# A change to a kernel

A Trainium2 kernel in raw Bass. Each change is traced through the code before it is run; then its result is given, and at the end why.

## The inputs

From the reference program:

~~~python
D_MODEL = 1024
BATCH = 1
SEQ = 2048
DEPTH = 1
EPS = 1e-6
HEAD_DIM = 64
GLA_HEADS = 4
GLA_DK = 48
GLA_DV = 96
GLA_WIDTH = GLA_HEADS * GLA_DV
GLA_GATE_RANK = 16
GLA_GATE_TEMP = 16.0
GLA_CHUNK = 64
LRU_WIDTH = 256
LRU_BLOCKS = 8
LRU_BLOCK = LRU_WIDTH // LRU_BLOCKS
LRU_C = 8.0
LRU_CONV = 4
SWA_HEADS = 6
SWA_WIDTH = SWA_HEADS * HEAD_DIM
DILATED_PATTERNS = ((128, 1), (512, 4), (2048, 16))
SWA_BLOCK = 128
ROPE_THETA = 500000.0
ROPE_DIM = HEAD_DIM // 4
MIX_WIDTH = GLA_WIDTH + LRU_WIDTH + SWA_WIDTH
FFN_DIM = 2816
FFN_CONV = 3
IN_SPLITS = (GLA_HEADS * GLA_DK, GLA_HEADS * GLA_DK, GLA_WIDTH, GLA_WIDTH, GLA_GATE_RANK,
             LRU_WIDTH, LRU_WIDTH, SWA_WIDTH, SWA_WIDTH, SWA_WIDTH)
IN_COLS = sum(IN_SPLITS)
kernel_name = 'hymba_style_gla_rglru_dilated_swa_trunk'
_drawn_inputs = setup_inputs
def setup_inputs(seed: int = 0) -> dict:
    key = jax.random.key(seed)
    ks = jax.random.split(key, 22)
    a0 = jax.random.uniform(ks[12], (DEPTH, LRU_WIDTH), jnp.float32, minval=0.9, maxval=0.999)
    a_base = a0 ** (1.0 / LRU_C)
    lru_lambda = jnp.log(a_base) - jnp.log1p(-a_base)
    return {
        'x': jax.random.normal(ks[0], (BATCH, SEQ, D_MODEL), jnp.float32),
        'norm_mix': _gain(ks[1], (DEPTH, D_MODEL)),
        'w_in': _normal(ks[2], (DEPTH, D_MODEL, IN_COLS), D_MODEL ** -0.5),
        'gla_w_gate': _normal(ks[3], (DEPTH, GLA_GATE_RANK, GLA_HEADS * GLA_DK), GLA_GATE_RANK ** -0.5),
        'gla_b_gate': _normal(ks[4], (DEPTH, GLA_HEADS * GLA_DK), 0.1),
        'gla_norm': _gain(ks[5], (DEPTH, GLA_DV)),
        'lru_conv_w': _normal(ks[6], (DEPTH, LRU_CONV, LRU_WIDTH), LRU_CONV ** -0.5),
        'lru_conv_b': _normal(ks[7], (DEPTH, LRU_WIDTH), 0.02),
        'lru_w_a': _normal(ks[8], (DEPTH, LRU_BLOCKS, LRU_BLOCK, LRU_BLOCK), LRU_BLOCK ** -0.5),
        'lru_b_a': _normal(ks[9], (DEPTH, LRU_WIDTH), 0.1),
        'lru_w_x': _normal(ks[10], (DEPTH, LRU_BLOCKS, LRU_BLOCK, LRU_BLOCK), LRU_BLOCK ** -0.5),
        'lru_b_x': _normal(ks[11], (DEPTH, LRU_WIDTH), 0.1),
        'lru_lambda': lru_lambda,
        'lru_norm': _gain(ks[13], (DEPTH, LRU_WIDTH)),
        'swa_norm': _gain(ks[14], (DEPTH, SWA_WIDTH)),
        'w_out': _normal(ks[15], (DEPTH, MIX_WIDTH, D_MODEL), MIX_WIDTH ** -0.5),
        'norm_ffn': _gain(ks[16], (DEPTH, D_MODEL)),
        'ffn_w_up': _normal(ks[17], (DEPTH, D_MODEL, 2 * FFN_DIM), D_MODEL ** -0.5),
        'ffn_conv_w': _normal(ks[18], (DEPTH, FFN_CONV, 2 * FFN_DIM), FFN_CONV ** -0.5),
        'ffn_conv_b': _normal(ks[19], (DEPTH, 2 * FFN_DIM), 0.02),
        'ffn_w_down': _normal(ks[20], (DEPTH, FFN_DIM, D_MODEL), FFN_DIM ** -0.5),
        'norm_final': _gain(ks[21], (D_MODEL,)),
    }
def setup_inputs(seed=0):
    import zlib
    import numpy as np
    out = dict(_drawn_inputs(seed))
    spreads = {}
    factors = {'gla_b_gate': 4.209, 'lru_b_a': 5.98, 'lru_b_x': 4.622, 'ffn_conv_b': 4.633}
    for name, (base, spread) in spreads.items():
        noise = np.random.default_rng([zlib.crc32(name.encode()), seed]).standard_normal(out[name].shape)
        drawn = base * np.exp(spread * noise) if base else spread * noise
        out[name] = __import__('jax').numpy.asarray(drawn.astype(out[name].dtype))
    for name, factor in factors.items():
        out[name] = (out[name] * factor).astype(out[name].dtype)
    return out
~~~

## The kernel

This version passes the check below. Parts that the changes do not touch are left out, as marked.

~~~python
from contextlib import ExitStack
import numpy as np
import concourse.bass as bass
from concourse import mybir
F32 = mybir.dt.float32
F32R = mybir.dt.float32r
BF16 = mybir.dt.bfloat16
ALU = mybir.AluOpType
ACT = mybir.ActivationFunctionType
AX = mybir.AxisListType
P = 128
D = 1024
KT = D // P
S = 2048
NB = 512
BLOCKS = S // NB
# ... lines 17 to 45 left out
def product(pe, out, w_hi, w_lo, x_hi, x_lo, x_ready=None):
# ... lines 47 to 50 left out
        pe.matmul(out, w_hi[k], x_hi[k], start=(k == 0), stop=False)
        pe.matmul(out, w_hi[k], x_lo[k], start=False, stop=False)
# ... lines 53 to 58 left out
        def sb(name, shape, dt=F32):
            return ctx.enter_context(nc.sbuf_tensor(name, shape, dt))
        def sem(name):
            used.append(nc.alloc_semaphore(name))
            return used[-1]
        x_hi = sb("ip_x_hi", [P, KT, S], F32R)
        x_lo = sb("ip_x_lo", [P, KT, S], F32R)
        w_hi = sb("ip_w_hi", [P, 2, KT, P], F32R)
        w_lo = sb("ip_w_lo", [P, 2, KT, P], F32R)
        w_raw = sb("ip_w_raw", [P, KT, P])
        staged = sb("ip_staged", [P, 2, NB])
        rstd = sb("ip_rstd", [P, S])
        MAP = 62464
        sb("front_map", [P, MAP // 4])
        gain = sb("ip_gain", [P, KT])
        ones = sb("ip_ones", [P, P])
        eps = sb("ip_eps", [P, 1])
        def placed(name, shape, offset, dt=F32):
            return nc.alloc_sbuf_tensor_at(name, shape, dt, offset=FRONT_ORIGIN + offset)
        x_in = placed("ip_x_in", [P, 2, KT, NB], 0)
        squares = placed("ip_squares", [P, 3, NB], 32768)
        total = placed("ip_total", [P, 2, 2, NB], 38912)
# ... lines 81 to 107 left out
        root = placed("lr_root", [P, LT, NB], 32768)
# ... lines 109 to 124 left out
        banks = [ctx.enter_context(nc.psum_tensor(f"ip_bank{i}", [P, NB], F32)) for i in range(8)]
# ... lines 126 to 133 left out
        square_ready = sem("ip_square_ready")
# ... lines 135 to 137 left out
        rstd_ready = sem("ip_rstd_ready")
        w_loaded = sem("ip_w_loaded")
        w_scaled = sem("ip_w_scaled")
        w_hi_ready = sem("ip_w_hi_ready")
        w_ready = sem("ip_w_ready")
        product_done = sem("ip_product_done")
        bank_free = sem("ip_bank_free")
        curved = sem("ip_curved")
        stored = [sem(f"ip_stored{i}") for i in range(2)]
# ... lines 147 to 214 left out
        def blk(b):
            return slice(b * NB, (b + 1) * NB)
# ... lines 217 to 852 left out
            def sum_squares(b):
                for odd in range(2):
                    pe.wait_ge(added[odd], KT // 2 * (b + 1))
                if b >= 2:
                    pe.wait_ge(bank_free, 8 + b - 1)
                elif b:
                    pe.wait_ge(std_ready, 1)
                for odd in range(2):
                    ins = pe.matmul(banks[SUM_BANK[b]][:, :], ones[:, :], total[:, b % 2, odd, :], start=(odd == 0),
                                    stop=(odd == 1))
                ins.then_inc(sum_done, 1)
# ... lines 864 to 978 left out
CW = HEADS * HD
# ... lines 980 to 991 left out
def dilated_attention(nc, proj_t, masks, ident, ident_bf, swa_gain, v_scratch, o_scratch, mix_t, w_down, s_t):
    with ExitStack() as ctx:
        used = []
        ctx.callback(free_semaphores, nc, used)
        def sb(name, shape, dt=F32):
            return ctx.enter_context(nc.sbuf_tensor("at_" + name, shape, dt))
        def sem(name):
            used.append(nc.alloc_semaphore("at_" + name))
            return used[-1]
# ... lines 1001 to 1004 left out
        gain = sb("gain", [P, GROUPS])
        eps = sb("eps", [P, 1])
# ... lines 1007 to 1017 left out
        squares = sb("squares", [P, CW])
# ... lines 1019 to 1022 left out
        def bank(name, n=1):
            return ctx.enter_context(nc.psum_tensor("at_" + name, [P, n * NB], F32))
# ... lines 1025 to 1058 left out
        stored = [sem(f"stored{i}") for i in range(2)]
# ... lines 1060 to 1063 left out
        rstd_ready = sem("rstd_ready")
# ... lines 1065 to 1070 left out
        def blk(b):
            return slice(b * NB, (b + 1) * NB)
# ... lines 1073 to 1549 left out
        lo = slice(head * HD, head * HD + rot // 2)
        hi = slice(head * HD + rot // 2, head * HD + rot)
# ... lines 1552 to 1565 left out
OUT_SLABS = KT // 2
HALVES = 2
HALF = S // HALVES
HB = HALF // NB
TAPS = 3
OC = KT // 2
# ... lines 1572 to 1579 stand in the diff
        def sb(name, shape, dt=F32):
            return ctx.enter_context(nc.sbuf_tensor("op_" + name, shape, dt))
# ... lines 1582 to 1601 stand in the diff
# ... lines 1602 to 1605 left out
        w_hi_ready = sem("w_hi_ready")
        w_ready = sem("w_ready")
        mix_loaded = [sem(f"mix_loaded{i}") for i in range(RING)]
        mix_hi_ready = sem("mix_hi_ready")
        mix_ready = sem("mix_ready")
        x_loaded = [sem(f"x_loaded{i}") for i in range(2)]
        product_done = sem("product_done")
        added = sem("added")
        square_ready = sem("square_ready")
        summed = sem("summed")
# ... lines 1616 to 1628 stand in the diff
        def _(sp):
# ... lines 1630 to 1637 left out
            def load_mix(b):
                for k in range(KT):
# ... lines 1640 to 1642 left out
                    if n >= RING:
# ... lines 1644 to 1655 stand in the diff
# ... lines 1656 to 1661 left out
            sp.dma_start(gain[:, :], norm_gain).then_inc(gain_in, 16)
            load_mix(1)
# ... lines 1664 to 1685 stand in the diff
                act.wait_ge(first_loaded, 16)
                act.activation(w_hi[:, :, 0:P], w_raw[:, 0, :, 0:P], ACT.Copy).then_inc(first_hi_ready, 1)
# ... lines 1688 to 1691 left out
            def high(b, ks):
                if b >= 2 and ks[0] == 0:
                    act.wait_ge(product_done, KT * (b - 1))
# ... lines 1695 to 1701 stand in the diff
                    act.wait_ge(added, n + 1)
# ... lines 1703 to 1708 stand in the diff
                act.wait_ge(std_ready, b + 1)
                act.activation(rstd[:, blk(b)], rstd[:, blk(b)], ACT.Exp, scale=-0.5).then_inc(rstd_ready, 1)
# ... lines 1711 to 1718 left out
            for b in range(BLOCKS):
                if b + 1 < BLOCKS:
                    high(b + 1, range(KT // 2))
                if b:
                    root(b - 1)
# ... lines 1724 to 1735 stand in the diff
                        ins = pool.tensor_tensor(total[:, b % 2, :], total[:, b % 2, :], squares[:, n % 2, :], ALU.add)
# ... lines 1737 to 1742 left out
        def _(dve):
# ... lines 1744 to 1748 left out
            def weights_low(n):
# ... lines 1750 to 1752 left out
                dve.tensor_tensor(w_lo[:, :, at], w_raw[:, n % 2, :, skip:], w_hi[:, :, at].bitcast(F32), ALU.subtract).then_inc(w_ready, 1)
# ... lines 1754 to 1760 stand in the diff
# ... lines 1761 to 1766 left out
            def norm(b, k):
                if b == 0 and k == 0:
# ... lines 1769 to 1775 stand in the diff
                first, second = xs[0], xs[1]
                if o == T1:
# ... lines 1778 to 1789 left out
                else:
                    if k == 0:
                        dve.wait_ge(h_stored[B10], 16)
# ... lines 1793 to 1798 stand in the diff
# ... lines 1799 to 1801 left out
# ... lines 1802 to 1814 stand in the diff
            def sum_squares(b):
                pe.wait_ge(summed, KT * (b + 1))
                if b:
                    pe.wait_ge(std_ready, b)
                pe.matmul(sum_bank[:, :], ones[:, :], total[:, b % 2, :], start=True, stop=True).then_inc(sum_done, 1)
            for b in range(BLOCKS):
                if b:
                    pe.wait_ge(mix_ready, KT * (b + 1))
                for m in range(KT):
# ... lines 1824 to 1830 left out
# ... lines 1831 to 1846 stand in the diff
        def sb(name, shape, dt=F32):
            return ctx.enter_context(nc.sbuf_tensor("ff_" + name, shape, dt))
# ... lines 1849 to 1855 stand in the diff
        MAP = 14 * TILE + RING * SLOT + 2 * 8192 + 4096 + 3 * 2048 + U_BYTES + 8192 + 8192 + 3 * 2048
# ... lines 1857 to 1887 stand in the diff
        ones = sb("ones", [P, P])
        eps = sb("eps", [P, 1])
        banks = [ctx.enter_context(nc.psum_tensor(f"ff_bank{i}", [P, NB], F32)) for i in range(8)]
        out_rstd = rstd[:, 0:HALF]
        total = rstd[:, HALF:S]
        consts_in = sem("consts_in")
# ... lines 1894 to 1907 stand in the diff
        product_done = sem("product_done")
# ... lines 1909 to 1923 left out
        d_hi_ready = sem("d_hi_ready")
        d_lo_ready = sem("d_lo_ready")
        down_done = sem("down_done")
# ... lines 1927 to 1930 left out
        square_ready = sem("square_ready")
# ... lines 1932 to 1935 left out
        rstd_ready = sem("rstd_ready")
# ... lines 1937 to 1940 left out
        DOWN = [("A11", "B11", 0, True), ("A12", "B21", 0, False), ("S2", "T2", 1, True), ("S1", "T1", 0, True),
                ("S3", "T3", 1, False), ("S4", "B22", 0, False), ("A22", "T4", 1, False)]
# ... lines 1943 to 1960 left out
        def slot(half, m):
            return (m + 5 * half) % RING
        def raw_number(half, n):
# ... lines 1964 to 1970 stand in the diff
            return slot(half, 3 + 2 * (n % 4))
# ... lines 1972 to 1983 left out
        def blk(b):
            return slice(b * NB, (b + 1) * NB)
# ... lines 1986 to 1988 left out
        def source(half, m):
            name, g = ORDER[m]
            if name in ("S1", "S2"):
                return s12[:, int(name[1]) - 1, :]
            return raw[:, g % 2, RAW_AT[name], :]
        NORM = [(B00, B00, 0, 0), (T3, "B01", 0, 1), (B11, B11, 1, 1), (B10, B10, 1, 0)]
# ... lines 1995 to 1999 left out
        def _(sp):
            def load_piece(half, i):
                at, _, kappa, b = NORM[i // KH]
# ... lines 2003 to 2010 stand in the diff
                    before, h = (g - 2, half) if g >= 2 else (g - 2 + PAIRS, half - 1)
# ... lines 2012 to 2021 stand in the diff
            def store_t(half, g):
                i, I = g // 2, KP * half + g // 2
# ... lines 2024 to 2056 left out
            def load_x(half, i):
# ... lines 2058 to 2066 left out
                sp.dma_start(x_of[b][:, k, :], x2_t[:, k, in_half(half, b)]).then_inc(x_in[2 * b + k // OC], 16)
            def store_out(half, b):
# ... lines 2069 to 2084 stand in the diff
                        store_out(0, 0)
# ... lines 2086 to 2109 left out
        def _(pool):
            def combine_b(o):
                for k in range(KH):
# ... lines 2113 to 2123 left out
                    else:
                        ins = pool.tensor_tensor(b_raw[:, T3, k, :], b_raw[:, B11, k, :], b_raw[:, T3, k, :], ALU.subtract)
                    ins.then_inc(t_ready, 1)
# ... lines 2127 to 2134 stand in the diff
                pool.tensor_tensor(s12[:, 0, :], raw[:, g % 2, 2, :], raw[:, g % 2, 3, :], ALU.add).then_inc(s_ready, 1)
                pool.wait_ge(s_ready, 4 * G + 1)
                if G:
                    pool.wait_ge(w_lo_ready, use_at(h, "S2", before) + 1)
                pool.tensor_tensor(s12[:, 1, :], s12[:, 0, :], raw[:, g % 2, 0, :], ALU.subtract).then_inc(s_ready, 1)
                pool.tensor_tensor(raw[:, g % 2, 2, :], raw[:, g % 2, 0, :], raw[:, g % 2, 2, :], ALU.subtract).then_inc(s_ready, 1)
# ... lines 2141 to 2180 left out
            def totals(half, ts):
                for t in ts:
# ... lines 2183 to 2185 left out
                    if t in (0, OC):
                        if half:
                            pool.wait_ge(sum_done, HB)
                        else:
                            pool.wait_ge(normed, 4 * KH)
                        pool.tensor_copy(total[:, blk(b)], squares[:, t % 2, :]).then_inc(totalled, 1)
# ... lines 2192 to 2201 stand in the diff
                    if half == 0 and g:
# ... lines 2203 to 2233 left out
        def _(act):
            def high_b(half, i):
# ... lines 2236 to 2238 left out
                elif o in NORM_AT:
                    if o == B11:
                        act.wait_ge(d_lo_ready, 2 * RAW_FIVE)
# ... lines 2242 to 2255 stand in the diff
                    act.wait_ge(product_done, USES * half + m - RING + 1)
                elif half:
                    j = slot(half, m)
                    if j < 3:
# ... lines 2260 to 2266 stand in the diff
                if G:
# ... lines 2268 to 2271 left out
            def tap(half, g, a):
                G = PAIRS * half + g
# ... lines 2274 to 2279 stand in the diff
                    I = G // 2
# ... lines 2281 to 2295 left out
            def high_step(half, n):
                N = STEPS * half + n
                act.wait_ge(d_in[raw_number(half, n)], 32 * loads_of(half, n))
                if n >= 4:
                    act.wait_ge(down_done, OC * (N - 3))
# ... lines 2301 to 2307 stand in the diff
                    act.wait_ge(down_done, down_count(half, KP - 1, o))
                    act.activation(e_down[:, o, :], banks[o][:, :], ACT.Copy).then_inc(e_down_ready, 1)
            def square(half, t):
# ... lines 2311 to 2314 left out
                    act.wait_ge(tail_summed, t - 3 * OC - 1)
# ... lines 2316 to 2321 stand in the diff
                    act.wait_ge(tail_summed, OC)
                else:
                    act.wait_ge(sum_done, n)
                act.activation(out_rstd[:, blk(b)], banks[SUM[b]][:, :], ACT.Ln, bias=eps[:, :], scale=1.0 / D).then_inc(std_ready, 1)
                act.wait_ge(std_ready, n)
# ... lines 2327 to 2345 stand in the diff
                    def high_next(i):
# ... lines 2347 to 2401 left out
        def _(dve):
            dve.memset(ones[:, :], 1.0).then_inc(consts_ready, 1)
            dve.memset(eps[:, :], EPS).then_inc(consts_ready, 1)
            def norm_b(i):
                slot, _, kappa, b = NORM[i // KH]
# ... lines 2407 to 2412 stand in the diff
                                         op0=ALU.mult, op1=ALU.mult).then_inc(normed, 1)
            def low_b(half, i):
                o, k = HI[i // KH], i % KH
                dve.wait_ge(b_hi_ready, 28 * half + 4 * HI_AT[o] + k + 1)
# ... lines 2417 to 2428 stand in the diff
                a, b = ((0, 0), (1, 1), (1, 0), (0, 1))[q]
# ... lines 2430 to 2467 left out
            def low_step(half, n):
# ... lines 2469 to 2475 stand in the diff
                at_start = OC * GROUPS_OF_DRAINS * half
# ... lines 2477 to 2485 left out
            def scale_out(half, b, tiles):
                dve.wait_ge(rstd_ready, HB * half + (1 if b else 2))
                for o in tiles:
                    at = x_of[b][:, o, :]
                    dve.scalar_tensor_tensor(out=at, in0=at, scalar=gain[:, 1, o:o + 1], in1=out_rstd[:, blk(b)],
# ... lines 2491 to 2503 stand in the diff
                    ahead = [LEAD + 7 * g + i for i in range(7)] if g + 1 < PAIRS else []
# ... lines 2505 to 2550 left out
        def _(pe):
            pe.wait_ge(consts_ready, 2)
            def multiply(half, m):
# ... lines 2554 to 2576 left out
                for k in range(KH):
# ... lines 2578 to 2584 stand in the diff
                N = STEPS * half + n
                q, i = divmod(n, KP)
                fresh = DOWN[q][3]
# ... lines 2588 to 2590 left out
                for o in range(OC):
# ... lines 2592 to 2597 left out
# ... lines 2598 to 2605 stand in the diff
                pe.matmul(banks[SUM[b]][:, :], ones[:, :], total[:, blk(b)], start=True, stop=True).then_inc(sum_done, 1)
# ... lines 2607 to 2612 stand in the diff
                    if n == 70:
# ... lines 2614 to 2628 left out
def program(nc, t, out_t):
# ... lines 2630 to 2632 left out
    mix_t = nc.dram_tensor("mix_t", [KT, P, S], F32, kind="Internal").ap()
    x2_t = nc.dram_tensor("x2_t", [P, KT, S], F32, kind="Internal").ap()
    h_t = nc.dram_tensor("h_t", [7, P, KH, NB], F32, kind="Internal").ap()
# ... lines 2636 to 2650 stand in the diff
# ... lines 2651 to 2684 left out
    conv = np.concatenate([a["ffn_conv_w"][0], a["ffn_conv_b"]])
# ... lines 2686 to 2691 left out
    out_t = nc.dram_tensor("out_t", [P, KT, S], F32, kind="ExternalOutput").ap()
# ... lines 2693 to 2695 left out
~~~

## The check

Each version is built for the chip and then run in the instruction-level simulator with its race detector on. The run must end, and the outputs must be finite and agree with the reference within bounds. A version can fail by a data race, a semaphore race, a deadlock, NaN or inf, wrong values, a read of memory that it has not written, or a refusal by the build. The simulator fills memory that was never written with NaN and refuses most reads of bytes that still belong to an earlier tile.

## Change 1, to the kernel above

~~~diff
--- before.py
+++ after.py
@@ -1572,8 +1572,12 @@
 KP = PAIRS // 2
 KH = KT // 2
 FFN_ORIGIN = 9344
+RING_SLOTS = 11
+AT_RING, AT_S, AT_B_HI, AT_RAW, AT_B_LO = 86048, 131104, 135200, 143392, 159776
+OP_SQUARES, OP_TOTAL, OP_MIX_EVEN, OP_W_RAW, OP_MIX_IN = 84000, 88096, 159776, 192544, 208928
 B00, T1, T2, B10, T3, T4, B11 = range(7)
-def output_projection(nc, mix_t, x_t, w_slabs, norm_gain, rstd, x2_t, h_t, origin):
+def output_projection(nc, mix_t, x_t, w_slabs, norm_gain, rstd, x2_t, h_t, origin,
+                      x2_stored, h_in, slab_in, slabs, h_raw, h_lo, h_hi, slab, slab_sums, slot, squares, total):
     with ExitStack() as ctx:
         used = []
         ctx.callback(free_semaphores, nc, used)
@@ -1582,20 +1586,23 @@
         def sem(name):
             used.append(nc.alloc_semaphore("op_" + name))
             return used[-1]
-        w_raw = sb("w_raw", [P, 2, KT, 2 * P])
-        x_third = nc.alloc_sbuf_tensor_at("op_x_third", [P, KT, NB], F32, offset=origin)
-        w_hi = sb("w_hi", [P, KT, D], F32R)
-        w_lo = sb("w_lo", [P, KT, D], F32R)
+        sb("map", [P, 217120 // 4])
+        def placed(name, shape, offset, dt=F32):
+            return nc.alloc_sbuf_tensor_at("op_" + name, shape, dt, offset=origin + offset)
         RING = 4
-        mix_in = sb("mix_in", [P, RING, NB])
-        mix_hi = sb("mix_hi", [P, 2, KT, NB], F32R)
-        mix_lo = sb("mix_lo", [P, 2, KT, NB], F32R)
-        x = sb("x", [P, 2, KT, NB])
-        squares = sb("squares", [P, 2, NB])
-        total = sb("total", [P, 2, NB])
-        ones = sb("ones", [P, P])
-        eps = sb("eps", [P, 1])
-        gain = sb("gain", [P, KT])
+        w_hi = placed("w_hi", [P, KT, D], 0, F32R)
+        w_lo = placed("w_lo", [P, KT, D], 32768, F32R)
+        x_first = placed("x_first", [P, KT, NB], 67616)
+        mix_odd = [placed(f"mix_odd_{name}", [P, KT, NB], 92192 + 16384 * i, F32R) for i, name in enumerate(("hi", "lo"))]
+        ones = placed("ones", [P, P], 124960)
+        eps = placed("eps", [P, 1], 125472)
+        gain = placed("gain", [P, KT], 125504)
+        x_second = placed("x_second", [P, KT, NB], 127008)
+        x_third = placed("x_third", [P, KT, NB], 143392)
+        mix_even = [placed(f"mix_even_{name}", [P, KT, NB], OP_MIX_EVEN + 16384 * i, F32R) for i, name in enumerate(("hi", "lo"))]
+        mix_hi, mix_lo = (mix_even[0], mix_odd[0]), (mix_even[1], mix_odd[1])
+        w_raw = placed("w_raw", [P, 2, KT, 2 * P], OP_W_RAW)
+        mix_in = placed("mix_in", [P, RING, NB], OP_MIX_IN)
         banks = [ctx.enter_context(nc.psum_tensor(f"op_bank{i}", [P, NB], F32)) for i in range(4)]
         sum_bank = ctx.enter_context(nc.psum_tensor("op_sum_bank", [P, NB], F32))
         consts_ready = sem("consts_ready")
@@ -1616,13 +1623,14 @@
         sum_done = sem("sum_done")
         std_ready = sem("std_ready")
         rstd_ready = sem("rstd_ready")
-        stored = sem("stored")
         gain_in = sem("gain_in")
         normed = sem("normed")
         t_ready = sem("t_ready")
+        slab_summed = sem("slab_summed")
+        h_hi_ready = sem("h_hi_ready")
         h_stored = [sem(f"h_stored{o}") for o in range(7)]
         block = ctx.enter_context(nc.Block())
-        xs = [x[:, 0, :, :], x[:, 1, :, :], x_third[:, :, :], x[:, 0, :, :]]
+        xs = [x_first[:, :, :], x_second[:, :, :], x_third[:, :, :], x_first[:, :, :]]
         def blk(b):
             return slice(b * NB, (b + 1) * NB)
         @block.sync
@@ -1644,12 +1652,23 @@
                         sp.wait_ge(mix_ready, n - RING + 1)
                     sp.dma_start(mix_in[:, n % RING, :], mix_t[k, :, blk(b)]).then_inc(mix_loaded[n % RING], 16)
             def load_x(b):
-                if b == 2:
-                    sp.wait_ge(w_ready, OUT_SLABS)
                 if b == 3:
                     sp.wait_ge(h_stored[T1], 16)
                     sp.wait_ge(h_stored[T4], 16)
                 sp.dma_start(xs[b], x_t[:, :, blk(b)]).then_inc(x_loaded[b % 2], 16)
+            def load_first_of_ffn():
+                sp.wait_ge(product_done, KT * 3)
+                for o in (B00, T1, T2, B10, T3, T4, B11):
+                    sp.wait_ge(h_stored[o], 16)
+                    if o == T3:
+                        sp.wait_ge(w_ready, OUT_SLABS)
+                    if o == B11:
+                        sp.wait_ge(mix_ready, KT * BLOCKS)
+                    sp.dma_start(h_raw[:, o, :, :], h_t[o]).then_inc(h_in[o], 16)
+                sp.wait_ge(x2_stored, 16 * 3)
+                sp.wait_ge(square_ready, KT * 3)
+                for g in range(2):
+                    sp.dma_start(slab[:, g, :, :], slabs[g]).then_inc(slab_in[g], 16)
             def store_h(o, at, done, count):
                 sp.wait_ge(done, count)
                 sp.dma_start(h_t[o], at).then_inc(h_stored[o], 16)
@@ -1664,22 +1683,21 @@
             load_x(2)
             for b in range(BLOCKS):
                 sp.wait_ge(added, KT * (b + 1))
-                sp.dma_start(x2_t[:, :, blk(b)], xs[b]).then_inc(stored, 16)
+                sp.dma_start(x2_t[:, :, blk(b)], xs[b]).then_inc(x2_stored, 16)
                 if b == 0:
                     load_mix(2)
                 if b == 1:
-                    store_h(B00, x[:, 0, 0:KH, :], normed, KH)
-                    store_h(B10, x[:, 0, KH:, :], normed, KT)
+                    store_h(B00, xs[0][:, 0:KH, :], normed, KH)
+                    store_h(B10, xs[0][:, KH:, :], normed, KT)
                     load_mix(3)
-                    store_h(B11, x[:, 1, KH:, :], normed, 2 * KT)
-                    store_h(T1, x[:, 0, 0:KH, :], t_ready, KH)
-                    store_h(T3, x[:, 1, 0:KH, :], t_ready, 2 * KH)
-                    store_h(T2, x[:, 1, KH:, :], t_ready, 3 * KH)
-                    store_h(T4, x[:, 0, KH:, :], t_ready, 4 * KH)
+                    store_h(B11, xs[1][:, KH:, :], normed, 2 * KT)
+                    store_h(T1, xs[0][:, 0:KH, :], t_ready, KH)
+                    store_h(T3, xs[1][:, 0:KH, :], t_ready, 2 * KH)
+                    store_h(T2, xs[1][:, KH:, :], t_ready, 3 * KH)
+                    store_h(T4, xs[0][:, KH:, :], t_ready, 4 * KH)
                     load_x(3)
-            sp.wait_ge(stored, 16 * BLOCKS)
-            for o in range(7):
-                sp.wait_ge(h_stored[o], 16)
+                if b == 2:
+                    load_first_of_ffn()
         @block.scalar
         def _(act):
             def first_high():
@@ -1695,7 +1713,7 @@
                 for k in ks:
                     n = KT * b + k
                     act.wait_ge(mix_loaded[n % RING], 16 * (n // RING + 1))
-                    act.activation(mix_hi[:, b % 2, k, :], mix_in[:, n % RING, :], ACT.Copy).then_inc(mix_hi_ready, 1)
+                    act.activation(mix_hi[b % 2][:, k, :], mix_in[:, n % RING, :], ACT.Copy).then_inc(mix_hi_ready, 1)
             def square(b):
                 for k in range(KT):
                     n = KT * b + k
@@ -1703,6 +1721,14 @@
                     if n >= 2:
                         act.wait_ge(summed, n - 1)
                     act.activation(squares[:, n % 2, :], xs[b][:, k, :], ACT.Square).then_inc(square_ready, 1)
+                    if b == BLOCKS - 1 and k == 4:
+                        high_first_of_ffn()
+            def high_first_of_ffn():
+                act.wait_ge(h_in[B00], 16)
+                for i in range(KH):
+                    act.activation(h_hi[:, i, :], h_raw[:, B00, i, :], ACT.Copy).then_inc(h_hi_ready, 1)
+                act.wait_ge(slab_in[0], 16)
+                act.activation(slot[:, 0, :], slab[:, 0, 0, :], ACT.Copy).then_inc(h_hi_ready, 1)
             def root(b):
                 act.wait_ge(sum_done, b + 1)
                 act.activation(rstd[:, blk(b)], sum_bank[:, :], ACT.Ln, bias=eps[:, :], scale=1.0 / D).then_inc(std_ready, 1)
@@ -1724,12 +1750,19 @@
                 if b + 1 < BLOCKS:
                     high(b + 1, range(KT // 2, KT))
                 square(b)
-            root(BLOCKS - 1)
         @block.gpsimd
         def _(pool):
+            def sums_of_first_slab():
+                pool.wait_ge(slab_in[0], 16)
+                pool.tensor_tensor(slab_sums[:, 0, :], slab[:, 0, 2, :], slab[:, 0, 3, :], ALU.add).then_inc(slab_summed, 1)
+                pool.wait_ge(slab_summed, 1)
+                pool.tensor_tensor(slab_sums[:, 1, :], slab_sums[:, 0, :], slab[:, 0, 0, :], ALU.subtract)
+                pool.tensor_tensor(slab[:, 0, 2, :], slab[:, 0, 0, :], slab[:, 0, 2, :], ALU.subtract)
             for b in range(BLOCKS):
-                for k in range(KT):
+                for k in range(KT if b + 1 < BLOCKS else KT - 1):
                     n = KT * b + k
+                    if n == KT * BLOCKS - 3:
+                        sums_of_first_slab()
                     pool.wait_ge(square_ready, n + 1)
                     if k:
                         pool.wait_ge(summed, n)
@@ -1754,7 +1787,7 @@
             def low(b, k):
                 n = KT * b + k
                 dve.wait_ge(mix_hi_ready, n + 1)
-                dve.tensor_tensor(mix_lo[:, b % 2, k, :], mix_in[:, n % RING, :], mix_hi[:, b % 2, k, :].bitcast(F32),
+                dve.tensor_tensor(mix_lo[b % 2][:, k, :], mix_in[:, n % RING, :], mix_hi[b % 2][:, k, :].bitcast(F32),
                                   ALU.subtract).then_inc(mix_ready, 1)
             first_low()
             low(0, 0)
@@ -1769,7 +1802,7 @@
                     dve.wait_ge(gain_in, 16)
                 if k == 0:
                     dve.wait_ge(rstd_ready, b + 1)
-                    dve.wait_ge(stored, 16 * (b + 1))
+                    dve.wait_ge(x2_stored, 16 * (b + 1))
                 dve.scalar_tensor_tensor(out=xs[b][:, k, :], in0=xs[b][:, k, :], scalar=gain[:, k:k + 1], in1=rstd[:, blk(b)],
                                          op0=ALU.mult, op1=ALU.mult).then_inc(normed, 1)
             def combine(o, k):
@@ -1793,6 +1826,12 @@
                     dve.wait_ge(t_ready, 2 * KH + k + 1)
                     ins = dve.tensor_tensor(first[:, KH + k, :], first[:, KH + k, :], second[:, KH + k, :], ALU.subtract)
                 ins.then_inc(t_ready, 1)
+            def low_first_of_ffn():
+                for i in range(KH):
+                    dve.wait_ge(h_hi_ready, i + 1)
+                    dve.tensor_tensor(h_lo[:, B00, i, :], h_raw[:, B00, i, :], h_hi[:, i, :].bitcast(F32), ALU.subtract)
+                dve.wait_ge(h_hi_ready, KH + 1)
+                dve.tensor_tensor(slot[:, 1, :], slab[:, 0, 0, :], slot[:, 0, :].bitcast(F32), ALU.subtract)
             for b in range(BLOCKS):
                 dve.wait_ge(x_loaded[b % 2], 16 * (b // 2 + 1))
                 for m in range(KT):
@@ -1802,13 +1841,14 @@
                     dve.wait_ge(product_done, n + 1)
                     at = xs[b][:, m, :]
                     dve.tensor_tensor(at, banks[n % 4][:, :], at, ALU.add).then_inc(added, 1)
+                    if b == BLOCKS - 1 and m == 5:
+                        low_first_of_ffn()
                     if b in (1, 2) and m in (3, 4):
                         for k in range(KH * (m - 3), KH * (m - 2)):
                             norm(b - 1, k)
                     if b == 2 and m in (4, 5, 6, 7):
                         for k in range(KH):
                             combine((T1, T3, T2, T4)[m - 4], k)
-            dve.wait_ge(rstd_ready, BLOCKS)
         @block.tensor
         def _(pe):
             pe.wait_ge(consts_ready, 2)
@@ -1831,16 +1871,16 @@
                     cols = slice(m * P, (m + 1) * P)
                     product(pe, banks[n % 4][:, :],
                             [w_hi[:, k, cols] for k in range(KT)], [w_lo[:, k, cols] for k in range(KT)],
-                            [mix_hi[:, b % 2, k, :] for k in range(KT)], [mix_lo[:, b % 2, k, :] for k in range(KT)],
+                            [mix_hi[b % 2][:, k, :] for k in range(KT)], [mix_lo[b % 2][:, k, :] for k in range(KT)],
                             (mix_ready,) if n == 0 else None).then_inc(product_done, 1)
                     if b and m == 0:
                         sum_squares(b - 1)
-            sum_squares(BLOCKS - 1)
 def three_passes(pe, out, w_hi, w_lo, x_hi, x_lo, first, last, resumed=False):
     pe.matmul(out, w_hi, x_hi, start=first, stop=False, skip_group_check=resumed)
     pe.matmul(out, w_hi, x_lo, start=False, stop=False, skip_group_check=resumed)
     return pe.matmul(out, w_lo, x_hi, start=False, stop=last, skip_group_check=resumed)
-def conv_ffn(nc, x2_t, h_t, slabs, w_down, conv, gains, rstd, a_t, s_t, t_t, out_t, origin):
+def conv_ffn(nc, x2_t, h_t, slabs, w_down, conv, gains, rstd, a_t, s_t, t_t, out_t, origin, x2_stored, h_in, slab_in,
+             b_raw, b_lo, b_hi_first, raw, s12, ring_first, op_squares, op_total):
     with ExitStack() as ctx:
         used = []
         ctx.callback(free_semaphores, nc, used)
@@ -1849,7 +1889,7 @@
         def sem(name):
             used.append(nc.alloc_semaphore("ff_" + name))
             return used[-1]
-        RING = 11
+        RING = RING_SLOTS
         SLOT = 2 * KH * P * 4
         TILE = KH * NB * 4
         U_BYTES = 2 * (TAPS - 1 + HALF) * 4 + 16
@@ -1857,31 +1897,23 @@
         sb("map", [P, MAP // 4])
         def placed(name, shape, offset, dt=F32):
             return nc.alloc_sbuf_tensor_at("ff_" + name, shape, dt, offset=origin + offset)
-        at_b_lo = 7 * TILE
-        at_ring = 14 * TILE
-        at_raw = at_ring + RING * SLOT
-        at_s = at_raw + 2 * 8192
-        at_e = at_s + 4096
+        at_e = 6 * TILE
         at_u = at_e + 3 * 2048
         at_y = at_u + U_BYTES
         at_sums = at_y + 8192
         at_t = at_sums + 8192
-        b_hi = placed("b_hi", [P, 7, KH, NB], 0, F32R)
-        b_lo = placed("b_lo", [P, 7, KH, NB], at_b_lo, F32R)
-        b_raw = placed("b_raw", [P, 7, KH, NB], at_b_lo)
-        ring = placed("ring", [P, RING, 2, KH * P], at_ring, F32R)
-        raw = placed("raw", [P, 2, 4, KH * P], at_raw)
-        s12 = placed("s12", [P, 2, KH * P], at_s)
+        b_hi = [b_hi_first] + [placed(f"b_hi{o}", [P, KH, NB], (o - 1) * TILE, F32R) for o in range(1, 7)]
+        ring = [ring_first] + [placed(f"ring{j}", [P, 2, KH * P], AT_RING + (RING - 1 - j) * SLOT, F32R) for j in range(1, RING)]
         e = placed("e", [P, 3, NB], at_e)
         u = placed("u", [P, 2, TAPS - 1 + HALF], at_u)
         y_gate = placed("y_gate", [P, HALF], at_y)
         y_val = placed("y_val", [P, HALF], at_y + 4096)
         t_sum = placed("t_sum", [P, 3, NB], at_t)
-        raw_ring = placed("raw_ring", [P, RING, 2, KH * P], at_ring)
+        raw_ring = [placed(f"raw_ring{j}", [P, 2, KH * P], AT_RING + (RING - 1 - j) * SLOT) for j in range(RING)]
         x_of = [placed("x_first", [P, KT, NB], at_t + 3 * 2048 - KT * 2048), placed("x_second", [P, KT, NB], at_e)]
         squares = placed("squares", [P, 2, NB], at_e + KT * 2048)
-        spare = placed("spare", [P, 2, 2, KH * P], 6 * KH * NB * 4)
-        e_down = placed("e_down", [P, OC, NB], at_raw + 8192)
+        spare = placed("spare", [P, 2, 2, KH * P], 5 * TILE)
+        e_down = placed("e_down", [P, OC, NB], AT_RAW + 8192)
         conv_all = sb("conv_all", [P, PAIRS, 2, TAPS + 1])
         halo = sb("halo", [P, PAIRS, 2, TAPS - 1])
         gain = sb("gain", [P, 2, KT])
@@ -1894,14 +1926,14 @@
         gain_in = sem("gain_in")
         consts_ready = sem("consts_ready")
         halo_zeroed = sem("halo_zeroed")
-        h_in = [sem(f"h_in{o}") for o in range(7)]
+        op_sum_done = sem("op_sum_done")
+        op_std_ready = sem("op_std_ready")
+        op_rstd_ready = sem("op_rstd_ready")
         x2_in = [sem(f"x2_in{i}") for i in range(4)]
         normed = sem("normed")
         t_ready = sem("t_ready")
         b_hi_ready = sem("b_hi_ready")
         b_lo_ready = sem("b_lo_ready")
-        first_in = sem("first_in")
-        slab_in = [sem(f"slab_in{i}") for i in range(2)]
         s_ready = sem("s_ready")
         w_hi_ready = sem("w_hi_ready")
         w_lo_ready = sem("w_lo_ready")
@@ -1964,7 +1996,7 @@
             return n % 5 if half or n < RAW_FIVE else (n - RAW_FIVE) % 3
         def raw_at(half, n, i):
             r = raw_number(half, n)
-            return raw_ring[:, slot(half, r), i, :] if r < 3 else spare[:, r - 3, i, :]
+            return raw_ring[slot(half, r)][:, i, :] if r < 3 else spare[:, r - 3, i, :]
         def raw_before(half, n):
             return [m for m in range(n) if raw_number(half, m) == raw_number(half, n)][-1]
         def act_slot(half, n):
@@ -2003,8 +2035,6 @@
                 if i == 0:
                     sp.wait_ge(product_done, USES * half)
                 sp.dma_start(b_raw[:, at, i % KH, :], x2_t[:, kappa * KH + i % KH, in_half(half, b)]).then_inc(x2_in[i // KH], 16)
-            def load_h(o):
-                sp.dma_start(b_raw[:, o, :, :], h_t[o]).then_inc(h_in[o], 16)
             def load_slab(half, g):
                 G = PAIRS * half + g
                 if G >= 2:
@@ -2012,10 +2042,7 @@
                     sp.wait_ge(w_lo_ready, use_at(h, "S4", before) + 1)
                 if half and g == 1:
                     sp.wait_ge(e_added, 3 * OC)
-                if G == 0:
-                    sp.dma_start(raw[:, 0, 1:4, :], slabs[0, :, 1:4, :]).then_inc(slab_in[0], 16)
-                else:
-                    sp.dma_start(raw[:, g % 2, :, :], slabs[g]).then_inc(slab_in[g % 2], 16)
+                sp.dma_start(raw[:, g % 2, :, :], slabs[g]).then_inc(slab_in[g % 2], 16)
             def store_a(half, g):
                 sp.wait_ge(gated, PAIRS * half + g + 1)
                 sp.dma_start(a_t[g, :, half * HALF:(half + 1) * HALF], y_val[:, :]).then_inc(a_stored, 16)
@@ -2069,16 +2096,9 @@
                 for o in range(0, KT, OC):
                     sp.wait_ge(out_ready, 2 * KT * half + (0 if b else KT) + o + OC)
                     sp.dma_start(out_t[:, o:o + OC, in_half(half, b)], x_of[b][:, o:o + OC, :]).then_inc(out_stored[b], 16)
-            sp.dma_start(raw[:, 0, 0, :], slabs[0, :, 0, :]).then_inc(first_in, 16)
-            load_h(B00)
-            load_slab(0, 0)
-            for o in (T1, T2, B10):
-                load_h(o)
-            load_slab(0, 1)
-            for o in (T3, T4, B11):
-                load_h(o)
             sp.dma_start(conv_all[:, :, :, :], conv).then_inc(consts_in, 16)
             sp.dma_start(gain[:, :, :], gains).then_inc(gain_in, 16)
+            sp.wait_ge(x2_stored, 16 * BLOCKS)
             for half in range(HALVES):
                 for g in range(PAIRS):
                     if half and g == 1:
@@ -2127,8 +2147,6 @@
             def sums_of_slab(half, g):
                 G = PAIRS * half + g
                 pool.wait_ge(slab_in[g % 2], 16 * (PAIRS // 2 * half + g // 2 + 1))
-                if G == 0:
-                    pool.wait_ge(first_in, 16)
                 if G:
                     before, h = (g - 1, half) if g else (PAIRS - 1, half - 1)
                     pool.wait_ge(w_lo_ready, use_at(h, "S1", before) + 1)
@@ -2192,10 +2210,10 @@
                     else:
                         pool.wait_ge(totalled, n)
                         pool.tensor_tensor(total[:, blk(b)], total[:, blk(b)], squares[:, t % 2, :], ALU.add).then_inc(totalled, 1)
+            pool.sem_inc(s_ready, 3)
             pool.memset(u[:, :, 0:TAPS - 1], 0.0).then_inc(halo_zeroed, 1)
             for half in range(HALVES):
                 if half == 0:
-                    sums_of_slab(0, 0)
                     last_sum_of_slab(0, 0)
                     sums_of_slab(0, 1)
                 for g in range(PAIRS):
@@ -2242,14 +2260,12 @@
                     act.wait_ge(normed, 4 * NORM_AT[o] + k + 1)
                 else:
                     act.wait_ge(t_ready, 4 * T_AT[o] + k + 1)
-                act.activation(b_hi[:, o, k, :], b_raw[:, o, k, :], ACT.Copy).then_inc(b_hi_ready, 1)
+                act.activation(b_hi[o][:, k, :], b_raw[:, o, k, :], ACT.Copy).then_inc(b_hi_ready, 1)
             def high_w(half, m):
                 name, g = ORDER[m]
                 G = PAIRS * half + g
                 if name[0] == "S":
                     act.wait_ge(s_ready, 4 * G + int(name[1]))
-                elif G == 0 and name == "A00":
-                    act.wait_ge(first_in, 16)
                 else:
                     act.wait_ge(slab_in[g % 2], 16 * (PAIRS // 2 * half + g // 2 + 1))
                 if m >= RING:
@@ -2260,7 +2276,7 @@
                         act.wait_ge(d_lo_ready, 2 * STEPS)
                     else:
                         act.wait_ge(down_done, OC * (STEPS - 4 + ((j - 3) // 2 - STEPS) % 4 + 1))
-                act.activation(ring[:, slot(half, m), 0, :], source(half, m), ACT.Copy).then_inc(w_hi_ready, 1)
+                act.activation(ring[slot(half, m)][:, 0, :], source(half, m), ACT.Copy).then_inc(w_hi_ready, 1)
             def keep(half, g, i):
                 G = PAIRS * half + g
                 act.wait_ge(product_done, use_at(half, ("A00", "S2", "S3")[i], g) + 1)
@@ -2274,6 +2290,8 @@
                 act.wait_ge(moved, 4 * G + (3 if a else 4))
                 if G:
                     act.wait_ge(gated, G) if a else act.wait_ge(a_stored, 16 * G)
+                if G == 0 and a == 0:
+                    act.wait_ge(x2_stored, 16 * BLOCKS)
                 if G and a == 0:
                     act.wait_ge(t_made, t_count(G - 1))
                 if G and a == 0 and G % 2:
@@ -2301,7 +2319,7 @@
                 else:
                     act.wait_ge(product_done, USES * half + 148 + 2 * n)
                 for i, to in enumerate((act_slot(half, n), weight_slot(half, n))):
-                    act.activation(ring[:, to, 0, :], raw_at(half, n, i), ACT.Copy).then_inc(d_hi_ready, 1)
+                    act.activation(ring[to][:, 0, :], raw_at(half, n, i), ACT.Copy).then_inc(d_hi_ready, 1)
             def keep_first_product(half):
                 act.wait_ge(w_lo_ready, USES * (half + 1))
                 for o in range(OC):
@@ -2316,6 +2334,12 @@
                 elif n >= 2:
                     act.wait_ge(totalled, n - 1)
                 act.activation(squares[:, t % 2, :], x_of[b][:, o, :], ACT.Square).then_inc(square_ready, 1)
+            def root_of_projection():
+                at = rstd[:, (BLOCKS - 1) * NB:]
+                act.wait_ge(op_sum_done, 1)
+                act.activation(at, banks[3][:, :], ACT.Ln, bias=eps[:, :], scale=1.0 / D).then_inc(op_std_ready, 1)
+                act.wait_ge(op_std_ready, 1)
+                act.activation(at, at, ACT.Exp, scale=-0.5).then_inc(op_rstd_ready, 1)
             def root(half, b):
                 n = HB * half + (1 if b else 2)
                 if half and b == 0:
@@ -2327,19 +2351,19 @@
                 act.activation(out_rstd[:, blk(b)], out_rstd[:, blk(b)], ACT.Exp, scale=-0.5).then_inc(rstd_ready, 1)
             for half in range(HALVES):
                 if half == 0:
-                    for i in range(7):
-                        if i == 0:
-                            high_w(0, 0)
+                    act.sem_inc(b_hi_ready, KH)
+                    act.sem_inc(w_hi_ready, 1)
+                    for i in range(1, 7):
+                        high_w(0, i)
                         for k in range(KH):
                             high_b(0, KH * i + k)
-                        if i:
-                            high_w(0, i)
                     act.wait_ge(consts_ready, 2)
                     act.wait_ge(consts_in, 16)
                     keep(0, 0, 0)
                     keep(0, 0, 1)
                     high_w(0, 7)
                     high_w(0, 8)
+                    root_of_projection()
                 for g in range(PAIRS):
                     ahead = [LEAD + 7 * g + i for i in range(7)] if g + 1 < PAIRS else []
                     ahead = [m for m in ahead if m < USES]
@@ -2407,6 +2431,7 @@
                 k = i % KH
                 if i == 0:
                     dve.wait_ge(gain_in, 16)
+                    dve.wait_ge(op_rstd_ready, 1)
                 dve.wait_ge(x2_in[i // KH], 16 * KH)
                 at = b_raw[:, slot, k, :]
                 dve.scalar_tensor_tensor(out=at, in0=at, scalar=gain[:, 0, kappa * KH + k:kappa * KH + k + 1], in1=rstd[:, in_half(1, b)],
@@ -2417,12 +2442,12 @@
                 if half:
                     reader = {B00: T1, T1: T2, T2: T4, B10: T4, T3: T3, T4: T4, B11: T3}[o]
                     dve.wait_ge(t_ready, 4 * T_AT[reader] + k + 1)
-                dve.tensor_tensor(b_lo[:, o, k, :], b_raw[:, o, k, :], b_hi[:, o, k, :].bitcast(F32), ALU.subtract).then_inc(b_lo_ready, 1)
+                dve.tensor_tensor(b_lo[:, o, k, :], b_raw[:, o, k, :], b_hi[o][:, k, :].bitcast(F32), ALU.subtract).then_inc(b_lo_ready, 1)
             def low_w(half, m):
                 M = USES * half + m
                 dve.wait_ge(w_hi_ready, M + 1)
                 at = slot(half, m)
-                dve.tensor_tensor(ring[:, at, 1, :], source(half, m), ring[:, at, 0, :].bitcast(F32),
+                dve.tensor_tensor(ring[at][:, 1, :], source(half, m), ring[at][:, 0, :].bitcast(F32),
                                   ALU.subtract).then_inc(w_lo_ready, 1)
             def move(half, g, q):
                 G = PAIRS * half + g
@@ -2469,7 +2494,7 @@
                 N = STEPS * half + n
                 for i, to in enumerate((act_slot(half, n), weight_slot(half, n))):
                     dve.wait_ge(d_hi_ready, 2 * N + i + 1)
-                    dve.tensor_tensor(ring[:, to, 1, :], raw_at(half, n, i), ring[:, to, 0, :].bitcast(F32),
+                    dve.tensor_tensor(ring[to][:, 1, :], raw_at(half, n, i), ring[to][:, 0, :].bitcast(F32),
                                       ALU.subtract).then_inc(d_lo_ready, 1)
             def drain(half, d):
                 q, b, o = DRAINS[d]
@@ -2491,13 +2516,12 @@
                                              op0=ALU.mult, op1=ALU.mult).then_inc(out_ready, 1)
             for half in range(HALVES):
                 if half == 0:
-                    for o in range(7):
-                        if o == 0:
-                            low_w(0, 0)
+                    dve.sem_inc(b_lo_ready, KH)
+                    dve.sem_inc(w_lo_ready, 1)
+                    for o in range(1, 7):
+                        low_w(0, o)
                         for i in range(4 * o, 4 * o + 4):
                             low_b(0, i)
-                        if o:
-                            low_w(0, o)
                     for m in range(7, LEAD):
                         low_w(0, m)
                 for g in range(PAIRS):
@@ -2578,7 +2602,7 @@
                     if g == 0:
                         pe.wait_ge(b_lo_ready, 28 * half + 4 * HI_AT[o] + k + 1)
                     cols = slice(k * P, (k + 1) * P)
-                    ins = three_passes(pe, out, ring[:, at, 0, cols], ring[:, at, 1, cols], b_hi[:, o, k, :], b_lo[:, o, k, :],
+                    ins = three_passes(pe, out, ring[at][:, 0, cols], ring[at][:, 1, cols], b_hi[o][:, k, :], b_lo[:, o, k, :],
                                        first and k == 0, k == KH - 1, not first)
                 ins.then_inc(product_done, 1)
             def down(half, n):
@@ -2598,8 +2622,8 @@
                     elif i == 0:
                         pe.wait_ge(drained, OC * (GROUPS_OF_DRAINS * half + q - 3) + o + 1)
                     cols = slice(o * P, (o + 1) * P)
-                    three_passes(pe, banks[OC * DOWN[q][2] + o][:, :], ring[:, weights, 0, cols], ring[:, weights, 1, cols],
-                                 ring[:, acts, 0, :], ring[:, acts, 1, :], fresh and i == 0, i == KP - 1, not fresh).then_inc(down_done, 1)
+                    three_passes(pe, banks[OC * DOWN[q][2] + o][:, :], ring[weights][:, 0, cols], ring[weights][:, 1, cols],
+                                 ring[acts][:, 0, :], ring[acts][:, 1, :], fresh and i == 0, i == KP - 1, not fresh).then_inc(down_done, 1)
             def sum_squares(half, b):
                 pe.wait_ge(drained, OC * GROUPS_OF_DRAINS * half + OC * (5 - b) + SUM[b] % OC + 1)
                 pe.wait_ge(totalled, 4 * OC * half + OC * (4 - b))
@@ -2607,6 +2631,9 @@
             for half in range(HALVES):
                 for m in range(USES):
                     multiply(half, m)
+                    if half == 0 and m == 0:
+                        pe.matmul(banks[3][:, :], ones[:, :], op_total[:, 1, :], start=True, stop=False)
+                        pe.matmul(banks[3][:, :], ones[:, :], op_squares[:, 1, :], start=False, stop=True).then_inc(op_sum_done, 1)
                     if half and m == 2:
                         sum_squares(0, 0)
                 for n in range(STEPS):
@@ -2636,15 +2663,30 @@
     a_t = nc.dram_tensor("a_t", [PAIRS, P, S], F32, kind="Internal").ap()
     s_t = nc.dram_tensor("s_t", [KP, P, 4, OC * P], F32, kind="Internal").ap()
     t_t = nc.dram_tensor("t_t", [4, KP, P, HALVES * NB], F32, kind="Internal").ap()
+    across = []
+    def ffn_placed(name, shape, offset, dt=F32):
+        return nc.alloc_sbuf_tensor_at("ff_" + name, shape, dt, offset=FFN_ORIGIN + offset)
+    ffn_places = [ffn_placed("b_raw", [P, 7, KH, NB], AT_B_LO), ffn_placed("b_lo", [P, 7, KH, NB], AT_B_LO, F32R),
+                  ffn_placed("b_hi_first", [P, KH, NB], AT_B_HI, F32R), ffn_placed("raw", [P, 2, 4, KH * P], AT_RAW),
+                  ffn_placed("s12", [P, 2, KH * P], AT_S),
+                  ffn_placed("ring0", [P, 2, KH * P], AT_RING + (RING_SLOTS - 1) * 2 * KH * P * 4, F32R),
+                  ffn_placed("op_squares", [P, 2, NB], OP_SQUARES), ffn_placed("op_total", [P, 2, NB], OP_TOTAL)]
+    def sem(name):
+        across.append(nc.alloc_semaphore(name))
+        return across[-1]
+    h_in = [sem(f"ff_h_in{o}") for o in range(7)]
+    slab_in = [sem(f"ff_slab_in{i}") for i in range(2)]
+    x2_stored = sem("op_x2_stored")
     with ExitStack() as ctx:
         ctx.enter_context(nc.sbuf_tensor("pad_to_1k", [P, 224], F32))
         mixer_front(nc, t["x_t"], t["norm_mix"], t["w_in"], t["rope"], proj_t, t["gla_w_gate"], t["gla_b_gate"], t["starts"], t["causal"], t["ident"],
                     t["gla_norm"], t["lru"], t["lru_w"], mix_t)
         dilated_attention(nc, proj_t, t["masks"].bitcast(BF16), t["ident"], t["ident_bf"].bitcast(BF16), t["swa_norm"], v_scratch, o_scratch, mix_t, t["w_down"], s_t)
     with ExitStack() as ctx:
+        ctx.callback(free_semaphores, nc, across)
         rstd = ctx.enter_context(nc.sbuf_tensor("ffn_rstd", [P, S], F32))
-        output_projection(nc, mix_t, t["x_t"], t["w_out"], t["gains"][:, 0, :], rstd, x2_t, h_t, FFN_ORIGIN)
-        conv_ffn(nc, x2_t, h_t, t["slabs"], t["w_down"], t["conv"], t["gains"], rstd, a_t, s_t, t_t, out_t, FFN_ORIGIN)
+        output_projection(nc, mix_t, t["x_t"], t["w_out"], t["gains"][:, 0, :], rstd, x2_t, h_t, FFN_ORIGIN, x2_stored, h_in, slab_in, t["slabs"], *ffn_places)
+        conv_ffn(nc, x2_t, h_t, t["slabs"], t["w_down"], t["conv"], t["gains"], rstd, a_t, s_t, t_t, out_t, FFN_ORIGIN, x2_stored, h_in, slab_in, *ffn_places)
 def pad_heads(w):
     out = np.zeros(w.shape[:-1] + (GP * P,), np.float32)
     for h in range(GH):
~~~

### Trace

1. The diff, in order.
- Constants: placement offsets. `output_projection` gets shared tensors and semaphores. Its buffers move into one 217120-byte map, and `mix_hi`/`mix_lo` become even and odd pairs.
- Semaphores: `stored` becomes `x2_stored`; `slab_summed` and `h_hi_ready` are new.
- SP: `load_first_of_ffn` runs after block 2. The final waits on `stored` and `h_stored` go.
- ACT: `high_first_of_ffn` is added and `root(3)` removed. Pool: first-slab sums are added and the last square is not added. DVE: `low_first_of_ffn` is added and the last `rstd_ready` wait removed. PE: `sum_squares(3)` is removed.
- `conv_ffn`: new placement, `b_hi` and `ring` as lists, first loads removed, `sem_inc` credits, and the last root rebuilt in `banks[3]`.
- `program`: ten semaphores and eight placed tensors are made before the mixers.

2. Does the projection map hold without overlap? `w_hi` 0..32768, `w_lo` ..65536, `x_first` 67616..84000, squares ..88096, total ..92192, `mix_odd` ..124960, ones ..125472, eps, gain 125504..125536, `x_second` 127008..143392, `x_third` ..159776, `mix_even` ..192544, `w_raw` ..208928, `mix_in` ..217120. These are disjoint. The old FFN MAP is 114688+45056+16384+4096+6144+8224+8192+8192+6144 = 217120, the same size. Base 9344 gives an end of 226464, and `conv_ffn` then adds small tensors as before. The projection adds none outside its map.

3. The FFN map: `b_hi1..6` 0..49152, e ..55296, u ..63520, y ..71712, sums ..79904, `t_sum` ..86048, ring ..131104, s12 ..135200, `b_hi_first` ..143392, raw ..159776, `b_lo` ..217120. It closes exactly. Ring slot j stands at 86048+(10-j)*4096, so slot 0 is 127008..131104 and slot 10 is 86048..90144.

4. Which projection bytes do the early loads hit? B00, T1, T2 and B10 cover 159776..192544, which is `mix_even`. `product_done` >= 24 ends its last readers, since block 3 uses the odd pair. T3 and T4 cover `w_raw`, guarded by `w_ready` >= 4. B11 covers `mix_in`, guarded by `mix_ready` >= 32. Slabs 0 and 1 cover `x_third`; `x2_stored` >= 48 and `square_ready` >= 24 guard them, and norm only ever handles blocks 0 and 1. `x2_stored` at 48 needs all three issued stores, because store 3 is issued later by the same SP.

5. ACT writes `h_hi` at 135200..143392, which is `xs[1][:, KH:, :]`. The stores of B11 and T2 read those bytes. Is T2's store finished? ACT waits only `h_in[B00]` >= 16, and SP issues that load after `h_stored[B00]`, before its wait on T2. `added` >= 29 brings `x_loaded` of block 3, hence T1 and T4. No printed wait on T2's own semaphore comes before that write.

6. A queue rule bears on that gap. The Trainium skill's DMA page says that within one queue of one SDMA engine a later descriptor's completion guarantees that an earlier one has finished reading, though not writing. Both transfers come from SP with 128 partitions outermost, so both use all 16 engines. The full 16 on `h_in[B00]` therefore implies that every engine's T2 reads are over. The hazard is a write after a read, exactly what that rule covers. A detector that counts only semaphores would still object, so a residual risk stays.

7. Slot 0, `slab_sums` and `slot[:, 1]` cover 127008..135200, where T3 is stored from. Their writers follow `slab_in[0]`, which SP issues after all seven `h_stored` waits. This one is covered by semaphores.

8. Can the new waits cycle? ACT stops after square k=4 of block 3 (n=28) for `slab_in[0]`. SP needs `square_ready` 24, `mix_ready` 32, `product_done` 24 and seven stores. ACT's `high(3)` runs before `square(2)`, and DVE's lows follow, so 32 is reachable. Pool stops at n=29 for the same load. DVE, after m=5, needs `h_hi_ready` 1..5, which ACT gives after `added` 29. Nobody in that set waits on a later one.

9. Block 3's sum of squares: Pool handles k=0..6 into `total[:, 1]`. Square n=31 lies in squares slot 1. PE adds `op_total[:, 1]` and `op_squares[:, 1]`, giving all eight terms once. Slot 1 of squares is 86048..88096 (ring 10) and slot 1 of total is 90144..92192 (ring 9). ACT fills rings 7 and 8 before `root_of_projection`, which waits `op_sum_done`, and rings 9 and 10 only after it. The bytes survive.

10. `banks[3]` holds the sum while PE may run on. The bank choice of `multiply` and its waits are in left-out lines, so no conflict can be shown.

11. Credits: the early work leaves `h_hi` (four tiles), slot 0, low parts and three slab sums. `b_hi_ready` and `b_lo_ready` get 4, `w_hi_ready` and `w_lo_ready` get 1, and `s_ready` gets 3. Loops then start at i=1, and DVE low B tiles at 4, so indices match. The `sem_inc` calls do not prove completion of old-block work. That rests on the Block exit, whose code is not printed. The same exit orders `squares`, `total` and `rstd` block 2. The projection's remaining semaphore counts have no late DMA incrementer, since h stores are all awaited.

12. The x2 store of block 3 may still read `x_first` 67616..84000 in the FFN. `y_val` at 67616 is written by `tap` a=0, which waits `x2_stored` >= 64, while a=1 writes `y_gate` 63520..67616 below it. `e` and `u` end at 63520. Reads of `x2_t` follow SP's wait for 64. `norm_b` waits `op_rstd_ready`, so rstd columns 1536.. are final.

13. Slab counts: slabs 0 and 1 raise each `slab_in` to 16, matching `g // 2 + 1`. S1, S2 and S3 use the same formulas as `sums_of_slab`, with a wait after the first sum. The in-place `h_lo` over `h_raw` follows ACT's read through `h_hi_ready`.

14. Weighing: the riskiest access is ACT's `h_hi` write over T2's store source. The later B00 load on the same rings, awaited to 16, closes it by read order alone. Layout, counts and credits agree. The forecast is a pass, with a race report as the main alternative, from that access or the unprinted bank and Block-exit lines.

Verdict before the run: it passes the check (chance of passing: 60 in 100).

### Result

The version passed the check. It also gave the right result on a Trainium2 chip.

## Why change 1 passed

A near version read memory that it had not written, or went out of bounds:

~~~text
RuntimeError: Attempt to read data for sbuf tensor ff_s12_13020 (id: 133) accessed memory that's potentially conflicting with
  - op_slab_sums_11516 (line 1590, 
~~~

From that version to this one:

~~~diff
--- before.py
+++ after.py
@@ -1577,5 +1577,6 @@
 OP_SQUARES, OP_TOTAL, OP_MIX_EVEN, OP_W_RAW, OP_MIX_IN = 84000, 88096, 159776, 192544, 208928
 B00, T1, T2, B10, T3, T4, B11 = range(7)
-def output_projection(nc, mix_t, x_t, w_slabs, norm_gain, rstd, x2_t, h_t, origin, x2_stored, h_in, slab_in, slabs):
+def output_projection(nc, mix_t, x_t, w_slabs, norm_gain, rstd, x2_t, h_t, origin,
+                      x2_stored, h_in, slab_in, slabs, h_raw, h_lo, h_hi, slab, slab_sums, slot, squares, total):
     with ExitStack() as ctx:
         used = []
@@ -1593,13 +1594,5 @@
         w_lo = placed("w_lo", [P, KT, D], 32768, F32R)
         x_first = placed("x_first", [P, KT, NB], 67616)
-        squares = placed("squares", [P, 2, NB], OP_SQUARES)
-        total = placed("total", [P, 2, NB], OP_TOTAL)
         mix_odd = [placed(f"mix_odd_{name}", [P, KT, NB], 92192 + 16384 * i, F32R) for i, name in enumerate(("hi", "lo"))]
-        h_raw = placed("h_raw", [P, 7, KH, NB], AT_B_LO)
-        h_hi = placed("h_hi", [P, KH, NB], AT_B_HI, F32R)
-        h_lo = placed("h_lo", [P, KH, NB], AT_B_LO, F32R)
-        slab = placed("slab", [P, 2, 4, KH * P], AT_RAW)
-        slab_sums = placed("slab_sums", [P, 2, KH * P], AT_S)
-        slot = placed("slot", [P, 2, KH * P], AT_RING + (RING_SLOTS - 1) * 2 * KH * P * 4, F32R)
         ones = placed("ones", [P, P], 124960)
         eps = placed("eps", [P, 1], 125472)
@@ -1837,5 +1830,5 @@
                 for i in range(KH):
                     dve.wait_ge(h_hi_ready, i + 1)
-                    dve.tensor_tensor(h_lo[:, i, :], h_raw[:, B00, i, :], h_hi[:, i, :].bitcast(F32), ALU.subtract)
+                    dve.tensor_tensor(h_lo[:, B00, i, :], h_raw[:, B00, i, :], h_hi[:, i, :].bitcast(F32), ALU.subtract)
                 dve.wait_ge(h_hi_ready, KH + 1)
                 dve.tensor_tensor(slot[:, 1, :], slab[:, 0, 0, :], slot[:, 0, :].bitcast(F32), ALU.subtract)
@@ -1887,5 +1880,6 @@
     pe.matmul(out, w_hi, x_lo, start=False, stop=False, skip_group_check=resumed)
     return pe.matmul(out, w_lo, x_hi, start=False, stop=last, skip_group_check=resumed)
-def conv_ffn(nc, x2_t, h_t, slabs, w_down, conv, gains, rstd, a_t, s_t, t_t, out_t, origin, x2_stored, h_in, slab_in):
+def conv_ffn(nc, x2_t, h_t, slabs, w_down, conv, gains, rstd, a_t, s_t, t_t, out_t, origin, x2_stored, h_in, slab_in,
+             b_raw, b_lo, b_hi_first, raw, s12, ring_first, op_squares, op_total):
     with ExitStack() as ctx:
         used = []
@@ -1909,13 +1903,6 @@
         at_sums = at_y + 8192
         at_t = at_sums + 8192
-        b_hi = [placed("b_hi_first", [P, KH, NB], AT_B_HI, F32R)]
-        b_hi += [placed(f"b_hi{o}", [P, KH, NB], (o - 1) * TILE, F32R) for o in range(1, 7)]
-        b_lo = placed("b_lo", [P, 7, KH, NB], AT_B_LO, F32R)
-        b_raw = placed("b_raw", [P, 7, KH, NB], AT_B_LO)
-        ring = [placed(f"ring{j}", [P, 2, KH * P], AT_RING + (RING - 1 - j) * SLOT, F32R) for j in range(RING)]
-        raw = placed("raw", [P, 2, 4, KH * P], AT_RAW)
-        s12 = placed("s12", [P, 2, KH * P], AT_S)
-        op_squares = placed("op_squares", [P, 2, NB], OP_SQUARES)
-        op_total = placed("op_total", [P, 2, NB], OP_TOTAL)
+        b_hi = [b_hi_first] + [placed(f"b_hi{o}", [P, KH, NB], (o - 1) * TILE, F32R) for o in range(1, 7)]
+        ring = [ring_first] + [placed(f"ring{j}", [P, 2, KH * P], AT_RING + (RING - 1 - j) * SLOT, F32R) for j in range(1, RING)]
         e = placed("e", [P, 3, NB], at_e)
         u = placed("u", [P, 2, TAPS - 1 + HALF], at_u)
@@ -2678,4 +2665,11 @@
     t_t = nc.dram_tensor("t_t", [4, KP, P, HALVES * NB], F32, kind="Internal").ap()
     across = []
+    def ffn_placed(name, shape, offset, dt=F32):
+        return nc.alloc_sbuf_tensor_at("ff_" + name, shape, dt, offset=FFN_ORIGIN + offset)
+    ffn_places = [ffn_placed("b_raw", [P, 7, KH, NB], AT_B_LO), ffn_placed("b_lo", [P, 7, KH, NB], AT_B_LO, F32R),
+                  ffn_placed("b_hi_first", [P, KH, NB], AT_B_HI, F32R), ffn_placed("raw", [P, 2, 4, KH * P], AT_RAW),
+                  ffn_placed("s12", [P, 2, KH * P], AT_S),
+                  ffn_placed("ring0", [P, 2, KH * P], AT_RING + (RING_SLOTS - 1) * 2 * KH * P * 4, F32R),
+                  ffn_placed("op_squares", [P, 2, NB], OP_SQUARES), ffn_placed("op_total", [P, 2, NB], OP_TOTAL)]
     def sem(name):
         across.append(nc.alloc_semaphore(name))
@@ -2692,6 +2686,6 @@
         ctx.callback(free_semaphores, nc, across)
         rstd = ctx.enter_context(nc.sbuf_tensor("ffn_rstd", [P, S], F32))
-        output_projection(nc, mix_t, t["x_t"], t["w_out"], t["gains"][:, 0, :], rstd, x2_t, h_t, FFN_ORIGIN, x2_stored, h_in, slab_in, t["slabs"])
-        conv_ffn(nc, x2_t, h_t, t["slabs"], t["w_down"], t["conv"], t["gains"], rstd, a_t, s_t, t_t, out_t, FFN_ORIGIN, x2_stored, h_in, slab_in)
+        output_projection(nc, mix_t, t["x_t"], t["w_out"], t["gains"][:, 0, :], rstd, x2_t, h_t, FFN_ORIGIN, x2_stored, h_in, slab_in, t["slabs"], *ffn_places)
+        conv_ffn(nc, x2_t, h_t, t["slabs"], t["w_down"], t["conv"], t["gains"], rstd, a_t, s_t, t_t, out_t, FFN_ORIGIN, x2_stored, h_in, slab_in, *ffn_places)
 def pad_heads(w):
     out = np.zeros(w.shape[:-1] + (GP * P,), np.float32)
~~~

The easiest place to break is data written in `output_projection` and read in `conv_ffn`. Pool writes the first slab's sums as `slab_sums`, and `source` later returns `s12[:, int(name[1]) - 1, :]` for S1 and S2, with no rewrite for slab 0, because the change removes `sums_of_slab(0, 0)` and credits `pool.sem_inc(s_ready, 3)`.

In the near version these were two allocations at one address: `slab_sums = placed("slab_sums", ..., AT_S)` in one function and `s12 = placed("s12", ..., AT_S)` in the other. The message refuses a read of `ff_s12` because those bytes still belong to `op_slab_sums`. The rule comes from the message and the stated check: ownership goes by the tensor that wrote, not by the address.

Here `ffn_placed("s12", [P, 2, KH * P], AT_S)` is made once in `program` and handed to both calls by `*ffn_places`, so writer and reader share one tensor. The same list carries the slabs, the B00 high and low parts, ring slot 0, the last squares and the total, which cross the same way. `h_lo[:, B00, i, :]` follows because the shared low tensor has seven tiles. The near version's bytes would probably have held the same values on a chip (not run).

The trace in hindsight. The forecast was right, but no step tested what the near run exposed. Steps 2 to 4 and 9 checked bytes, which the near version also had right; none asked whether writer and reader use one tensor. Step 11 listed the data that crosses and checked only the credits.

Step 12 is incomplete: block 3's `x_first`, 67616..84000, also overlaps sums (71712..79904) and t_sum up to 84000, and it tests only `y_val`; their first writers are partly unprinted.

Step 5's T2 gap rests on step 6's read-order rule. The pass shows that the detector did not report it, and does not prove the ordering. Steps 10 and 11 rest on left-out lines for the banks and the Block exit; no failure was reported there.

To carry over. When a change makes one stage fill SBUF bytes that a later stage reads, check that both use the same allocated tensor: this simulator refused a read through a second tensor placed at the identical offset.
